# Per-expert chunk widths for the MoE expert stream, a permuted hidden layout for contiguous W2 loads, and merged gate/transposed tiles with one more weight buffer

A Trainium2 kernel in Tile, reviewed for correctness before it was run.

## The reference

~~~python
import math
import jax, jax.numpy as jnp
from jax import lax
import numpy as np
D_MODEL = 1024
BATCH = 1
SEQ = 256
DEPTH = 2
DA_HEADS = 4
DA_WIDTH = D_MODEL // 2
DA_HEAD_DIM = DA_WIDTH // (2 * DA_HEADS)
HG_HEADS = 4
HG_WIDTH = D_MODEL // 4
HG_KEY_DIM = HG_WIDTH // HG_HEADS
HG_VAL_DIM = HG_WIDTH // HG_HEADS
HG_CHUNK = 64
POOL_WINDOWS = (2, 4, 8, 16)
POOL_WIDTH = D_MODEL // 4
POOL_GROUP = POOL_WIDTH // len(POOL_WINDOWS)
D_MIX = DA_WIDTH + HG_WIDTH + POOL_WIDTH
PROJ_SIZES = (DA_WIDTH, DA_WIDTH, DA_WIDTH, HG_HEADS * HG_KEY_DIM, HG_HEADS * HG_KEY_DIM, HG_WIDTH, HG_WIDTH, POOL_WIDTH)
D_IN = sum(PROJ_SIZES)
ATTN_BLOCK = 128
ROPE_THETA = 10000.0
MASK_VALUE = -1e30
TINY = 1e-30
FFN_DIM = 11 * D_MODEL // 4
N_EXPERTS = 8
TOP_K = 2
EXPERT_DIM = 7 * D_MODEL // 2
N_DENSE = (DEPTH + 1) // 2
N_MOE = DEPTH // 2
ALPHA = (2 * DEPTH) ** 0.25
BETA = (8 * DEPTH) ** -0.25
EPS = 1e-5
kernel_name = 'hybrid_diffattn_hgrn2_pool_moe_deepnorm_adaln'
def layer_norm(x, g, b):
    xf = x.astype(jnp.float32)
    mu = jnp.mean(xf, axis=-1, keepdims=True)
    var = jnp.mean(jnp.square(xf - mu), axis=-1, keepdims=True)
    return ((xf - mu) * lax.rsqrt(var + EPS)).astype(x.dtype) * g + b
def rms_norm(x, g):
    xf = x.astype(jnp.float32)
    return (xf * lax.rsqrt(jnp.mean(xf * xf, axis=-1, keepdims=True) + EPS)).astype(x.dtype) * g
def rotary(x, pos):
    d = x.shape[-1]
    inv_freq = 1.0 / (ROPE_THETA ** (jnp.arange(0, d, 2, dtype=jnp.float32) / d))
    ang = pos.astype(jnp.float32)[:, None] * inv_freq[None, :]
    cos = jnp.cos(ang)[None, :, None, :]
    sin = jnp.sin(ang)[None, :, None, :]
    xf = x.astype(jnp.float32)
    x1, x2 = xf[..., : d // 2], xf[..., d // 2:]
    return jnp.concatenate([x1 * cos - x2 * sin, x2 * cos + x1 * sin], axis=-1).astype(x.dtype)
def diff_attention(q, k, v, lam, lam_init, norm_g):
    B, S, NH2, d = q.shape
    H = NH2 // 2
    nblk = S // ATTN_BLOCK
    kT = k.transpose(0, 2, 1, 3)
    vT = v.transpose(0, 2, 1, 3)
    qb = (q * (d ** -0.5)).reshape(B, nblk, ATTN_BLOCK, NH2, d).transpose(1, 0, 3, 2, 4)
    key_pos = jnp.arange(S)
    def block(args):
        q_blk, start = args
        s = jnp.einsum('bnqd,bnkd->bnqk', q_blk, kT).astype(jnp.float32)
        q_pos = start + jnp.arange(ATTN_BLOCK)
        s = jnp.where(key_pos[None, :] <= q_pos[:, None], s, MASK_VALUE)
        p = jax.nn.softmax(s, axis=-1).reshape(B, H, 2, ATTN_BLOCK, S)
        a = p[:, :, 0] - lam * p[:, :, 1]
        return jnp.einsum('bhqk,bhkd->bhqd', a.astype(v.dtype), vT)
    starts = jnp.arange(nblk) * ATTN_BLOCK
    o = lax.map(block, (qb, starts))
    o = o.transpose(1, 0, 3, 2, 4).reshape(B, S, H, 2 * d)
    o = rms_norm(o, norm_g) * (1.0 - lam_init)
    return o.reshape(B, S, H * 2 * d)
def hgrn2(q, f_logit, i, g, lb, norm_g):
    B, S, H, dk = q.shape
    dv = i.shape[-1]
    C = HG_CHUNK
    nc = S // C
    zf = f_logit.astype(jnp.float32)
    lbh = lb.reshape(H, dk).astype(jnp.float32)
    f = lbh + (1.0 - lbh) * jax.nn.sigmoid(zf)
    log_f = jnp.log(jnp.maximum(f, TINY))
    key = (1.0 - lbh) * jax.nn.sigmoid(-zf)
    val = jax.nn.silu(i.astype(jnp.float32))
    qf = q.astype(jnp.float32)
    def to_chunks(t):
        return t.reshape(B, nc, C, H, t.shape[-1]).transpose(1, 0, 3, 2, 4)
    causal = jnp.tril(jnp.ones((C, C), dtype=bool))[None, None, :, :, None]
    def step(state, inp):
        qc, kc, vc, lfc = inp
        b = jnp.cumsum(lfc, axis=2)
        diff = b[:, :, :, None, :] - b[:, :, None, :, :]
        decay = jnp.where(causal, jnp.exp(jnp.where(causal, diff, 0.0)), 0.0)
        scores = jnp.sum(qc[:, :, :, None, :] * kc[:, :, None, :, :] * decay, axis=-1)
        o = jnp.einsum('bhts,bhsv->bhtv', scores, vc) + jnp.einsum('bhtk,bhkv->bhtv', qc * jnp.exp(b), state)
        b_last = b[:, :, -1:, :]
        new_state = jnp.exp(b_last[:, :, 0, :])[..., None] * state + jnp.einsum('bhsk,bhsv->bhkv', kc * jnp.exp(b_last - b), vc)
        return new_state, o
    state0 = jnp.zeros((B, H, dk, dv), jnp.float32)
    _, o = lax.scan(step, state0, (to_chunks(qf), to_chunks(key), to_chunks(val), to_chunks(log_f)))
    o = o.transpose(1, 0, 3, 2, 4).reshape(B, S, H, dv).astype(g.dtype)
    o = rms_norm(o, norm_g) * jax.nn.silu(g)
    return o.reshape(B, S, H * dv)
def multiscale_pool(u, w, scale):
    B, S, _ = u.shape
    uf = u.astype(jnp.float32)
    csum = jnp.pad(jnp.cumsum(uf, axis=1), ((0, 0), (1, 0), (0, 0)))
    t = jnp.arange(S)
    outs = []
    for gi, win in enumerate(POOL_WINDOWS):
        sl = slice(gi * POOL_GROUP, (gi + 1) * POOL_GROUP)
        cs = csum[:, :, sl]
        lo = jnp.maximum(t + 1 - win, 0)
        total = cs[:, 1:] - cs[:, lo]
        count = (t + 1 - lo).astype(jnp.float32)
        outs.append(total / count[None, :, None] - uf[:, :, sl])
    pooled = jnp.stack(outs, axis=2).astype(u.dtype)
    y = jnp.einsum('bsgc,gcd->bsgd', pooled, w)
    return y.reshape(B, S, POOL_WIDTH) * scale
def token_mixer(h, w_in, lam_qk, attn_g, lb, hg_g, pool_w, pool_scale, w_out, layer_idx, pos):
    B, S, _ = h.shape
    proj = h @ w_in
    splits = [int(v) for v in np.cumsum(PROJ_SIZES)[:-1]]
    q, k, v, hq, hf, hi, hgate, pu = jnp.split(proj, splits, axis=-1)
    q = rotary(q.reshape(B, S, 2 * DA_HEADS, DA_HEAD_DIM), pos)
    k = rotary(k.reshape(B, S, 2 * DA_HEADS, DA_HEAD_DIM), pos)
    v = v.reshape(B, S, DA_HEADS, 2 * DA_HEAD_DIM)
    lam_init = 0.8 - 0.6 * math.exp(-0.3 * layer_idx)
    lq = lam_qk.astype(jnp.float32)
    lam = jnp.exp(jnp.sum(lq[0] * lq[1])) - jnp.exp(jnp.sum(lq[2] * lq[3])) + lam_init
    a = diff_attention(q, k, v, lam, lam_init, attn_g)
    r = hgrn2(hq.reshape(B, S, HG_HEADS, HG_KEY_DIM), hf.reshape(B, S, HG_HEADS, HG_KEY_DIM),
              hi.reshape(B, S, HG_HEADS, HG_VAL_DIM), hgate.reshape(B, S, HG_HEADS, HG_VAL_DIM), lb, hg_g)
    p = multiscale_pool(pu, pool_w, pool_scale)
    return jnp.concatenate([a, r, p], axis=-1) @ w_out
def swiglu(h, w1, w3, w2):
    return (jax.nn.silu(h @ w1) * (h @ w3)) @ w2
def moe_ffn(h, router_w, w1, w3, w2):
    logits = (h @ router_w).astype(jnp.float32)
    top_v, top_i = lax.top_k(logits, TOP_K)
    gates = jax.nn.softmax(top_v, axis=-1)
    combine = jnp.sum(jax.nn.one_hot(top_i, N_EXPERTS, dtype=jnp.float32) * gates[..., None], axis=-2)
    y = jnp.zeros_like(h)
    for e in range(N_EXPERTS):
        y = y + combine[..., e:e + 1].astype(h.dtype) * swiglu(h, w1[e], w3[e], w2[e])
    return y
def setup_inputs(seed: int = 0) -> dict:
    key = jax.random.key(seed)
    ks = jax.random.split(key, 24)
    D = D_MODEL
    def nrm(k, shape, std):
        return jax.random.normal(k, shape, jnp.float32) * std
    return {
        'x': nrm(ks[0], (BATCH, SEQ, D), 1.0),
        'c': nrm(ks[1], (BATCH, D), 1.0),
        'w_ada': nrm(ks[2], (DEPTH, D, 6 * D), 0.1 * D ** -0.5),
        'b_ada': nrm(ks[3], (DEPTH, 6 * D), 0.02),
        'w_in': nrm(ks[4], (DEPTH, D, D_IN), D ** -0.5),
        'lam_qk': nrm(ks[5], (DEPTH, 4, DA_HEAD_DIM), 0.1),
        'attn_norm_g': 1.0 + nrm(ks[6], (DEPTH, 2 * DA_HEAD_DIM), 0.02),
        'hg_lb_logits': nrm(ks[7], (DEPTH, HG_HEADS * HG_KEY_DIM), 0.5),
        'hg_norm_g': 1.0 + nrm(ks[8], (DEPTH, HG_VAL_DIM), 0.02),
        'pool_w': nrm(ks[9], (DEPTH, len(POOL_WINDOWS), POOL_GROUP, POOL_GROUP), POOL_GROUP ** -0.5),
        'pool_scale': 1.0 + nrm(ks[10], (DEPTH, POOL_WIDTH), 0.02),
        'w_out': nrm(ks[11], (DEPTH, D_MIX, D), BETA * D_MIX ** -0.5),
        'ln1_g': 1.0 + nrm(ks[12], (DEPTH, D), 0.02),
        'ln1_b': nrm(ks[13], (DEPTH, D), 0.02),
        'ln2_g': 1.0 + nrm(ks[14], (DEPTH, D), 0.02),
        'ln2_b': nrm(ks[15], (DEPTH, D), 0.02),
        'ffn_w1': nrm(ks[16], (N_DENSE, D, FFN_DIM), D ** -0.5),
        'ffn_w3': nrm(ks[17], (N_DENSE, D, FFN_DIM), D ** -0.5),
        'ffn_w2': nrm(ks[18], (N_DENSE, FFN_DIM, D), BETA * FFN_DIM ** -0.5),
        'router_w': nrm(ks[19], (N_MOE, D, N_EXPERTS), D ** -0.5),
        'exp_w1': nrm(ks[20], (N_MOE, N_EXPERTS, D, EXPERT_DIM), D ** -0.5),
        'exp_w3': nrm(ks[21], (N_MOE, N_EXPERTS, D, EXPERT_DIM), D ** -0.5),
        'exp_w2': nrm(ks[22], (N_MOE, N_EXPERTS, EXPERT_DIM, D), BETA * EXPERT_DIM ** -0.5),
    }
def reference(x, c, w_ada, b_ada, w_in, lam_qk, attn_norm_g, hg_lb_logits, hg_norm_g, pool_w, pool_scale,
              w_out, ln1_g, ln1_b, ln2_g, ln2_b, ffn_w1, ffn_w3, ffn_w2, router_w, exp_w1, exp_w3, exp_w2):
    S = x.shape[1]
    pos = jnp.arange(S)
    P = jax.nn.softmax(hg_lb_logits.astype(jnp.float32), axis=0)
    lbs = jnp.cumsum(P, axis=0) - P[0:1]
    cond = jax.nn.silu(c)
    for l in range(DEPTH):
        mod = (cond @ w_ada[l] + b_ada[l])[:, None, :]
        sh1, sc1, g1, sh2, sc2, g2 = jnp.split(mod, 6, axis=-1)
        h = x * (1.0 + sc1) + sh1
        m = token_mixer(h, w_in[l], lam_qk[l], attn_norm_g[l], lbs[l], hg_norm_g[l], pool_w[l], pool_scale[l],
                        w_out[l], l, pos)
        x = layer_norm(ALPHA * x + (1.0 + g1) * m, ln1_g[l], ln1_b[l])
        h = x * (1.0 + sc2) + sh2
        if l % 2 == 0:
            f = swiglu(h, ffn_w1[l // 2], ffn_w3[l // 2], ffn_w2[l // 2])
        else:
            f = moe_ffn(h, router_w[l // 2], exp_w1[l // 2], exp_w3[l // 2], exp_w2[l // 2])
        x = layer_norm(ALPHA * x + (1.0 + g2) * f, ln2_g[l], ln2_b[l])
    return x
_drawn_inputs = setup_inputs
def setup_inputs(seed=0):
    import zlib
    import numpy as np
    out = dict(_drawn_inputs(seed))
    spreads = {}
    factors = {'attn_norm_g': 5.911, 'hg_norm_g': 8.0, 'pool_scale': 5.558}
    for name, (base, spread) in spreads.items():
        noise = np.random.default_rng([zlib.crc32(name.encode()), seed]).standard_normal(out[name].shape)
        drawn = base * np.exp(spread * noise) if base else spread * noise
        out[name] = __import__('jax').numpy.asarray(drawn.astype(out[name].dtype))
    for name, factor in factors.items():
        out[name] = (out[name] * factor).astype(out[name].dtype)
    return out
~~~

## The kernel before

This version passed the check below.

Parts that the change does not touch are left out, as marked.

~~~python
import math
from contextlib import ExitStack
import numpy as np
import concourse.bass as bass
import concourse.tile as tile
from concourse import mybir
from concourse._compat import with_exitstack
from concourse.bass import ds
F32 = mybir.dt.float32
F32R = mybir.dt.float32r
BF16 = mybir.dt.bfloat16
U8 = mybir.dt.uint8
I32 = mybir.dt.int32
AF = mybir.ActivationFunctionType
ALU = mybir.AluOpType
AX = mybir.AxisListType
PSUM = bass.MemoryType.PSUM
E = mybir.EngineType
P = 128
D = 1024
T = 256
NB = T // P
KD = D // P
DEPTH = 2
HEADS = 4
FFN = 2816
NE = 8
EDIM = 3584
ALPHA = (2 * DEPTH) ** 0.25
EPS = 1e-5
TINY = 1e-30
LNC = 2.0 ** -50
MASKV = -1e30
LEVELS = (1, 2, 4, 8, 16, 32, 64, 128)
WINDOWS = (2, 4, 8, 16)
RAW, XRAW = 5, 11
HL, RT = 4, 6
LSUB = ("dpp", "dpp", "dp")
BG = (0, 1, 0, 1)
TURNS = ((10, 19, 20), (8, 12, 16, 19, 20))
ORDER = "paprar"
OUTORDER = ((0,), (1,), (3, 2))
NEND = (384, 256)
OUTS = ((0, 1), (1, 1), (0, 0), (1, 0))
C_ID, C_IOTA, C_TRI, C_E8, C_AT, C_CAP, C_BEF, C_ROW, C_PERSIST = 0, 128, 256, 384, 392, 400, 408, 472, 480
H_C, H_ROWS, H_END = C_PERSIST, C_PERSIST + 8, C_PERSIST + 264
R_ATT, R_PS, R_HG, R_LN = 0, 2, 6, 8
C_LEV, C_MASK, C_ROT, C_MH, C_POOL = 480, 1376, 1504, 1760, 2912
C_END = 4448
RANKS = (7, 6, 0, 5, 1, 4, 3, 2)
GROUPS = ((64, 32), (128, 32), (32,), (128,), (32,), (64,), (64,), (32,))
CAPS = tuple(sum(g) for g in GROUPS)
CHUNKS = ((0, 1024), (1024, 1024), (2048, 1024), (3072, 512))
TURNOVER = "02020202414414717717353535356666"
STREAM = [(int(v), TURNOVER[:i].count(v)) for i, v in enumerate(TURNOVER)]
BATCHES = ((0,), (2,), (4, 1), (7, 3), (5, 6))
WIDEST = max(sum(CAPS[v] for v in vs) for vs in BATCHES)
OVER = 6
def _consts():
    c = np.zeros((P, C_END), np.float32)
    i = np.arange(P)
    c[:, C_ID:C_ID + P] = np.eye(P)
    c[:, C_IOTA:C_IOTA + P] = i[None, :]
    c[:, C_TRI:C_TRI + P] = i[:, None] < i[None, :]
    c[:, C_E8:C_E8 + NE] = np.arange(NE)[None, :]
    c[:, C_BEF:C_BEF + NE * NE] = (np.arange(NE)[None, :] < np.arange(NE)[:, None]).reshape(1, -1)
    c[:, C_AT:C_AT + NE] = np.array(RANKS)[None, :]
    c[:, C_CAP:C_CAP + NE] = np.array(CAPS)[None, :]
    q = i // 32
    for n, m in enumerate((q % 2 == 0, q % 2 == 1, q < 2, q >= 2, i % 32 == 0)):
        c[:, C_ROW + n] = m
    c[:, C_MASK:C_MASK + P] = np.where(i[None, :] > i[:, None], np.float32(MASKV), 0)
    inv = (np.float32(1.0) / (np.float32(10000.0) ** (np.arange(0, 64, 2, dtype=np.float32) / np.float32(64)))).astype(np.float32)
    ang = np.arange(T, dtype=np.float32)[:, None] * inv[None, :]
    cos, sin = np.cos(ang).astype(np.float32), np.sin(ang).astype(np.float32)
    for b in range(NB):
        s = slice(b * P, (b + 1) * P)
        c[:, C_ROT + b * 128:C_ROT + b * 128 + 128] = np.concatenate([cos[s], cos[s], -sin[s], sin[s]], 1)
    for n, B in enumerate(LEVELS[:-1]):
        t, u = i[None, :], i[:, None]
        mid = (t // (2 * B)) * 2 * B + B
# ... lines 82 to 87 left out
    t = np.arange(T)
    for g, w in enumerate(WINDOWS):
        lo = np.maximum(t + 1 - w, 0)
        cnt = (t + 1 - lo).astype(np.float32)
# ... lines 92 to 96 left out
def vw(ap, dims):
    return bass.AP(tensor=ap.tensor, offset=ap.offset, ap=[list(ap.ap[0])] + [list(d) for d in dims])
def bcast_rows(ap_1d, n, offset=0):
    return bass.AP(tensor=ap_1d.tensor, offset=ap_1d.offset + offset, ap=[[0, P], [1, n]])
@with_exitstack
def trunk(ctx, tc, x, w_ada, b_ada, w_in, pool_w, w_out, ln1_g, ln1_b, ln2_g, ln2_b, ffn_w1, ffn_w3, ffn_w2,
          router_w, exp_w1, exp_w3, exp_w2, head, wide, cst, out):
    nc = tc.nc
    mm, tr = nc.tensor.matmul, nc.tensor.transpose
    act = nc.scalar.activation
    V, G = nc.vector, nc.gpsimd
    def tl(pool, shape, dt, tag, bufs=None):
        return pool.tile(shape, dt, name=tag, tag=tag, bufs=bufs)
    per = ctx.enter_context(tc.tile_pool(name="per", bufs=1))
    rawp = ctx.enter_context(tc.tile_pool(name="rawp", bufs=RAW))
    pre = ctx.enter_context(ExitStack())
    psp = pre.enter_context(tc.tile_pool(name="psp", bufs=2, space=PSUM))
    pp = pre.enter_context(tc.tile_pool(name="pp", bufs=1))
    mixs = ctx.enter_context(ExitStack())
    wp = mixs.enter_context(tc.tile_pool(name="wp", bufs=1, side="right"))
    mx = mixs.enter_context(tc.tile_pool(name="mx", bufs=1, side="right"))
# ... lines 118 to 133 left out
    hl = {"x": 0, "i": 0, "s": 0, "ph": 0}
    def raw_tile(dt=F32):
        if hl["x"]:
            hl["i"] = (hl["i"] + 1) % (RAW + XRAW)
            if hl["i"] >= RAW:
                return tl(pe, [P, 2048], dt, "raw", bufs=XRAW)
        return tl(rawp, [P, 2048], dt, "raw", bufs=RAW)
    def raw_half(src):
        r = raw_tile()
        n = src.shape[1] * src.shape[2]
        v = r[:, :n].rearrange("p (k f) -> p k f", k=src.shape[1])
        nc.sync.dma_start(v, src)
        return r, v, n
    def raw_piece(w, r0, nr, c0, n):
        return raw_half(w[ds(r0, nr), c0:c0 + n].rearrange("(k p) f -> p k f", p=P))[1]
    def split_half(src):
        r, v, n = raw_half(src)
        kk = src.shape[1] // 2
        m = n // 2
        parts = []
        for i in range(2):
            h, l = (tl(wp, [P, 1024], F32R, t_, bufs=HL)[:, :m] for t_ in ("wh", "wl"))
            ri = r[:, i * m:(i + 1) * m]
            pat = LSUB[hl["ph"]]
            hl["s"] += 1
            eng = pat[hl["s"] % len(pat)] == "p"
            hl["act"] = act(h, ri, AF.Copy)
            hl["sub", eng] = (G if eng else V).tensor_tensor(l, ri, h.bitcast(F32), op=ALU.subtract)
            parts.append((i * kk, kk, h.rearrange("p (k f) -> p k f", k=kk), l.rearrange("p (k f) -> p k f", k=kk)))
        return parts
    def piece(w, r0, nr, c0, n):
        return split_half(w[ds(r0, nr), c0:c0 + n].rearrange("(k p) f -> p k f", p=P))
    def col_half(w, c0, n, h, r0=0):
        return piece(w, r0 + h * 512, 512, c0, n)
    def row_half(w, r0):
        return piece(w, r0, 256, 0, D)
    x_t = [tl(per, [P, D], F32, f"x{b}") for b in range(NB)]
    cp = tl(per, [P, H_ROWS], F32, "cp")
    nc.sync.dma_start(cp, head[:, :H_ROWS])
    rows = t1()
    nc.sync.dma_start(rows, head[:, H_ROWS:])
# ... lines 175 to 189 left out
    LN = {}
# ... lines 191 to 199 left out
    G.memset(brow, 0.0)
    def ada_load(l, c0):
        src = w_ada[l][:, c0:c0 + 512].rearrange("(p k) f -> p k f", k=KD)
        return [raw_half(src[:, 4 * h:4 * h + 4, :])[1] for h in range(2)]
# ... lines 204 to 230 left out
    AB = {(l, s): (tl(per, [P, KD], F32, f"A{l}{s}"), tl(per, [P, KD], F32, f"B{l}{s}"))
          for l in range(DEPTH) for s in range(2)}
    def affine_half(l, sub, gk, bk, hf):
        A, B = AB[l, sub]
# ... lines 235 to 247 left out
    class Act:
        def __init__(self, n=2):
            self.h = [None] * n
            self.l = [None] * n
        def new(self, i):
            self.h[i], self.l[i] = rt(), rt()
        def H(self, k, s):
# ... lines 255 to 267 left out
    def both_to_hT(AB_, dst, hf, jp, ps=None):
        A, B = AB_
# ... lines 270 to 276 left out
    def to_hT(src, AB_, dst, b, hf, after=None, ps=None):
        A, B = AB_
# ... lines 279 to 288 left out
        return last
    def acc3(ps, lH, lL, rH, rL, ks, first, last):
        n = len(ks)
        for i, (a, w) in enumerate(ks):
# ... lines 293 to 358 left out
    def mixer(l, hT, inputs=None):
        W = w_in[l]
        def proj(c0, n, ps, apart=False):
            ps += [ps_a() for _ in range(NB)]
            pieces = [(0, lambda: piece(W, 0, D, c0, n))] if n == 256 else [(4 * h, lambda h=h: col_half(W, c0, n, h)) for h in range(2)]
            for h, load in pieces:
# ... lines 365 to 367 left out
                for k0, kk, wH, wL in ws:
                    for b in range(NB):
                        part(ps[b], n, b, h + k0, kk, wH, wL)
                    yield
        def part(ps, n, b, k0, kk, wH, wL):
            bs = slice(b * P, (b + 1) * P)
            acc3(ps[:, :n], lambda k: hT.H(k, bs), lambda k: hT.L(k, bs), lambda k: wH[:, k, :], lambda k: wL[:, k, :],
# ... lines 375 to 548 left out
        S = [tl(mx, [P, 4, P], F32, f"S{b}") for b in range(NB)]
        SX = tl(mx, [P, 4, P], F32, "SX")
# ... lines 551 to 559 left out
        def levels(g):
            X = []
            for pr in range(2):
# ... lines 563 to 572 left out
                E_ = tl(mx, [P, 2, T], F32, "E", bufs=2)
# ... lines 574 to 576 left out
                for lv in range(2):
                    B = LEVELS[2 * g + lv]
# ... lines 579 to 728 left out
    def resid_norm(b, halves, gate):
        st = resid(b, halves, gate)
        norm(x_t[b], *row_stats(x_t[b], st=st))
        return x_t[b]
    def norm_to_hT(acc, gate, AB_, hT, together):
        for b in range(NB):
            resid_norm(b, acc[b], gate)
# ... lines 736 to 744 left out
    def ln_rows(g, b_, l, alloc):
# ... lines 746 to 750 left out
        return t_
    def new_x(gb):
        for b in range(NB):
            for a, op in zip(gb, (ALU.mult, ALU.add)):
                slow.append(lambda b=b, a=a, op=op: G.tensor_tensor(x_t[b], x_t[b], a, op=op))
    def queue_mod(l, sub, gk, bk):
# ... lines 757 to 760 left out
        for hf in range(2):
            for which in (sub * 3 + 1, sub * 3):
                bg.append(lambda which=which, hf=hf: go(which, hf))
    def queue_gate(l, which):
        box = []
        for hf in range(2):
            def go(hf=hf):
                if not box:
                    box.append(t4())
                ada_gate_half(l, which, box[0], hf)
            bg.append(go)
        return box
    hT = Act()
    def first_load(hf):
        raws = [ada_load(0, which * D + hf * 512) for which in (1, 0)]
        if hf == 0:
            for b in range(NB):
                nc.sync.dma_start(x_t[b], x[0, b * P:(b + 1) * P, :])
        return raws
    first_ps = []
    def first_turn(hf):
        hT.new(hf)
        first_ps[:] = [both_turned(hf, jp, ps_c()) for jp in range(2)]
    def first_sums(hf, i, raws, between=None):
# ... lines 785 to 788 left out
    def first_apply(hf):
        affine_half(0, 0, None, None, hf)
        for jp in range(2):
            both_to_hT(AB[0, 0], hT, hf, jp, first_ps[jp])
    first_input = first_load, first_sums, first_turn, first_apply
    gate1 = queue_gate(0, 2)
    queue_mod(0, 1, LN["g1", 0], LN["b1", 0])
    acc = mixer(0, hT, first_input)
    background(9)
    gb = ln_rows(ln1_g, ln1_b, 0, t4)
    hT = Act()
    for hf in range(2):
        hT.new(hf)
    norm_to_hT(acc, gate1[0], AB[0, 1], hT, True)
    new_x(gb)
    hl["ph"] = 1
    gate2 = queue_gate(0, 5)
# ... lines 806 to 810 left out
    f0, downs = 0, []
    for fc, n in enumerate(widths):
        nj = n // P
        pu = [(ps_b, ps_c)[j % 2]() for j in range(nj)]
        for wi, w in enumerate((ffn_w1, ffn_w3)):
            if fc and wi:
                background()
            for h in range(2):
                for k0, kk, wH, wL in col_half(w[0], f0, n, h):
                    for j in range(nj):
                        js = slice(j * P, (j + 1) * P)
                        o_ = pu[j][:, wi * T:(wi + 1) * T]
                        for k in range(kk):
                            mm(o_, wH[:, k, js], hT.H(4 * h + k0 + k, full), start=h + k0 + k == 0, stop=False)
                            mm(o_, wH[:, k, js], hT.L(4 * h + k0 + k, full), start=False, stop=False)
                        for k in range(kk):
                            mm(o_, wL[:, k, js], hT.H(4 * h + k0 + k, full), start=False, stop=4 * h + k0 + k == KD - 1)
        aside()
        gt_ = Act(1)
        if fc % 2:
            gt_.h[0], gt_.l[0] = (tl(mx, [P, 4, T], F32R, "X", bufs=3) for _ in range(2))
        else:
            gt_.new(0)
        for j in range(nj):
            s = t1()
            act(s, pu[j][:, :T], AF.Silu)
            V.tensor_mul(s, s, pu[j][:, T:])
            split_to(s, gt_.h[0][:, j, :], gt_.l[0][:, j, :])
        def down(fc=fc, nj=nj, f0=f0, gt_=gt_):
            end = fc == len(widths) - 1
            ws = [(2 * q + w[0],) + w[2:] for q in range(nj // 2) for w in row_half(ffn_w2[0], f0 + q * 256)]
            for part in ([ws] if end else [[w] for w in ws]):
                for b in range(NB):
                    bs = slice(b * P, (b + 1) * P)
                    for hf in range(2):
                        cs = slice(hf * 512, hf * 512 + 512)
                        for j, wH, wL in part:
                            acc3(yacc[b][hf], lambda k: gt_.H(k, bs), lambda k: gt_.L(k, bs),
                                 lambda k: wH[:, k, cs], lambda k: wL[:, k, cs], [(j, 0)],
                                 fc + j == 0, end and j == nj - 1)
        downs.append(down)
        if fc:
            downs.pop(0)()
        f0 += n
    downs.pop(0)()
    background(9)
    gb = ln_rows(ln2_g, ln2_b, 0, t4)
    hT = Act()
    for hf in range(2):
        hT.new(hf)
    norm_to_hT(yacc, gate2[0], AB[1, 0], hT, False)
    new_x(gb)
    hl["ph"] = 2
    gate1_ = queue_gate(1, 2)
    queue_mod(1, 1, LN["g1", 1], LN["b1", 1])
    gate2 = queue_gate(1, 5)
    acc = mixer(1, hT)
    background(9)
    rw = tl(per, [P, KD, NE], F32, "rw")
    nc.sync.dma_start(rw, router_w[0].rearrange("(k p) e -> p k e", p=P))
    W1, W3, W2 = (w[0].rearrange("e a b -> (e a) b") for w in (exp_w1, exp_w3, exp_w2))
    def up_pieces(e, W, ci):
        c0, n = CHUNKS[ci]
        kk = 2048 // n
        for k0 in range(0, KD, kk):
            yield k0, kk, raw_piece(W, e * D + k0 * P, kk * P, c0, n)
    def down_pieces(e, ci):
        c0, n = CHUNKS[ci]
        for q in range(n // 256):
            yield raw_piece(W2, e * EDIM + c0 + q * 256, 256, 0, D)
    ups = [up_pieces(0, W, 0) for W in (W1, W3)]
    early = [[p_ for _, p_ in zip(range(n), u)] for n, u in zip((4, RAW - 4), ups)]
    mixs.close()
    pe = ctx.enter_context(tc.tile_pool(name="pe", bufs=1, side="right"))
    hl["x"], hl["i"] = XRAW, RAW - 1
    rts = ctx.enter_context(ExitStack())
    rp = rts.enter_context(tc.tile_pool(name="rp", bufs=1, side="right"))
    g2 = tl(pe, [P, D], F32, "g2")
    early[1] += ups[1]
    early_down = list(down_pieces(0, 0))
    xa = []
    A1, B1 = AB[1, 1]
    e3 = [P, NB, NE]
    def sm(shape, tag, dt=F32):
        return tl(pe, shape, dt, tag)
    rwA, rwB = (tl(rp, [P, KD, NE], F32, t_) for t_ in ("rwA", "rwB"))
    V.tensor_mul(rwA, rw, A1[:, :, None].to_broadcast([P, KD, NE]))
    V.tensor_mul(rwB, rw, B1[:, :, None].to_broadcast([P, KD, NE]))
    sums = sm([P, 2, NE], "sums")
    psum_ = ps_c()
    for n, w in enumerate((rwA, rwB)):
        mm(psum_[:, n * 64:n * 64 + 64], ones, w.rearrange("p k e -> p (k e)"), start=True, stop=True)
    V.reduce_sum(sums, psum_[:, :128].rearrange("p (n k e) -> p n e k", n=2, k=KD), axis=AX.X)
    V.tensor_scalar_mul(sums[:, 0, :], sums[:, 0, :], -1.0)
    hT = tl(rp, [P, KD, T], F32, "hT32")
    lgp = ps_c()
    lg = sm(e3, "lg")
    moments = []
    for b in range(NB):
        z = x_t[b]
        bs = slice(b * P, (b + 1) * P)
        st = resid(b, acc[b], gate1_[0])
        for hf in range(2):
            ps = ps_b()
            for j in range(4):
                k = hf * 4 + j
                tr(ps[:, j * P:(j + 1) * P], z[:, k * P:(k + 1) * P], ident)
            act(hT[:, hf * 4:hf * 4 + 4, bs], ps.rearrange("p (a t) -> p a t", a=4), AF.Copy)
            for k in range(hf * 4, hf * 4 + 4):
                mm(lgp[:, b * NE:(b + 1) * NE], hT[:, k, bs], rwA[:, k, :], start=k == 0, stop=k == KD - 1)
        mu, rs = row_stats(z, st=st)
        norm(z, mu, rs)
        moments.append((mu, rs))
    for b, (mu, rs) in enumerate(moments):
        V.scalar_tensor_tensor(lg[:, b, :], sums[:, 0, :], mu, lgp[:, b * NE:(b + 1) * NE], op0=ALU.mult, op1=ALU.add)
        V.scalar_tensor_tensor(lg[:, b, :], lg[:, b, :], rs, sums[:, 1, :], op0=ALU.mult, op1=ALU.add)
    act(g2, gate2[0], AF.Copy)
    def first_max(vals, vmax, onehot, tmp, imin):
        V.reduce_max(vmax, vals, axis=AX.X)
        V.tensor_tensor(tmp, vals, vmax.to_broadcast([P, NE]), op=ALU.is_equal)
        V.scalar_tensor_tensor(tmp, e8, -float(NE), tmp, op0=ALU.add, op1=ALU.mult)
        V.tensor_reduce(imin, tmp, axis=AX.X, op=ALU.min)
        V.tensor_scalar_add(imin, imin, float(NE))
        V.tensor_tensor(onehot, e8, imin.to_broadcast([P, NE]), op=ALU.is_equal)
# ... lines 935 to 937 left out
    e4 = [P, NB, NE, NE]
    ab, tb = (tl(rp, e4, F32, t_) for t_ in ("above", "tied"))
    other, own = (lg[:, :, None, :].to_broadcast(e4), lg[:, :, :, None].to_broadcast(e4))
    V.tensor_tensor(tb, other, own, op=ALU.is_equal)
# ... lines 942 to 973 left out
    psU = ex.enter_context(tc.tile_pool(name="psU", bufs=5, space=PSUM))
    psX = ex.enter_context(tc.tile_pool(name="psX", bufs=3, space=PSUM))
    ep = ex.enter_context(tc.tile_pool(name="ep", bufs=1))
    def ps_x():
        return tl(psX, [P, 512], F32, "psx")
    def ps_u():
        return tl(psU, [P, 512], F32, "psu")
    g2s = {P: g2}
    for M in (64, 32):
        g2s[M] = tl(ep, [P, 512], F32, f"g2_{M}")
        for c in range(P // M):
            r, cs = slice(c * M, c * M + M), slice(c % 2 * 512, c % 2 * 512 + 512)
            G.tensor_copy(g2s[M][r], g2[r, cs])
    def gather(parts, tag):
        n = sum(g.M for g in parts)
        Sb = tl(ep, [P, NB * WIDEST], F32, "Sb")[:, :NB * n].rearrange("p (b s) -> p b s", b=NB)
        xs = tl(ep, [P, KD * WIDEST], F32, f"xs{tag % 2}")[:, :KD * n].rearrange("p (k s) -> p k s", k=KD)
        o = 0
        for g in parts:
            for b in range(NB):
                V.tensor_scalar(Sb[:, b, o:o + g.M], iota[:, :g.M], g.rk[b], g.sl[b], op0=ALU.is_equal, op1=ALU.mult)
            g.xs = xs[:, :, o:o + g.M]
            o += g.M
        GK = min(1 << (512 // n).bit_length() - 1, KD)
        for k0 in range(0, KD, GK):
            ps = ps_x()[:, :GK * n].rearrange("p (k s) -> p k s", k=GK)
            for j in range(GK):
                k = k0 + j
                for b in range(NB):
                    mm(ps[:, j, :], x_t[b][:, k * P:(k + 1) * P], Sb[:, b, :], start=b == 0, stop=b == NB - 1)
            for j in range(GK):
                k = k0 + j
                act(xs[:, k, :], ps[:, j, :], AF.Identity, bias=B1[:, k:k + 1], scale=A1[:, k:k + 1])
    class Group:
        def __init__(self, M, o, rk, sl, tag):
            self.M, self.T = M, P // M
            if o:
                r_ = tl(ep, [P, NB], F32, f"rk{tag}")
                for b in range(NB):
                    V.tensor_scalar_add(r_[:, b:b + 1], rk[b], -float(o))
                rk = [r_[:, b:b + 1] for b in range(NB)]
            self.rk, self.sl = rk, sl
            self.y = None
        def rows(self, j):
            return slice(j * self.M, j * self.M + self.M)
        def back(self, parts):
            V.tensor_mul(self.y, self.y, g2s[self.M])
            if self.M < P:
                yh, yl = parts
                act(yh, self.y, AF.Copy)
                V.tensor_sub(yl, self.y, yh.bitcast(F32))
            Sg = tl(ep, [P, NB, P], F32, "Sg")
            for b in range(NB):
                V.tensor_scalar(Sg[:, b].rearrange("p (a s) -> p a s", s=self.M),
                                iota[:, None, :self.M].to_broadcast([P, self.T, self.M]), self.rk[b], self.sl[b],
                                op0=ALU.is_equal, op1=ALU.mult)
            pt = ps_x()
            for b in range(NB):
                tr(pt[:, b * P:(b + 1) * P], Sg[:, b, :], ident)
            ptv = pt[:, :NB * P].rearrange("p (b t) -> p b t", b=NB)
            if self.M == P:
                ST = tl(ep, [P, NB, P], F32, "STw")
                act(ST, ptv, AF.Copy)
                self.pairs = [[(ST, self.y[:, hf * 512:hf * 512 + 512])] for hf in range(2)]
                return
            self.pairs = []
            for hf in range(2):
                ST = tl(ep, [P, NB, P], F32R, "ST", bufs=4)
                m = C_ROW + hf + (2 if self.M == 64 else 0)
                act(ST, ptv, AF.Copy, scale=cp[:, m:m + 1])
                self.pairs.append([(ST, yh), (ST, yl)])
    class Part:
        def __init__(self, group, n):
            self.of, self.M, self.T, self.rows = group, group.M, group.T, group.rows
            self.F = n // self.T
            self.u = []
            self.g = tl(ep, [P, self.F], F32, "g" if self.M < P else "gb", bufs=2 if self.M < P else 1)
        def banks(self, wi):
            if 2 * self.F <= 512:
                if wi == 0:
                    self.u.append(ps_u())
                return [self.u[0][:, wi * self.F:(wi + 1) * self.F]]
            new = [ps_u() for _ in range(self.F // 512)]
            self.u += new
            return new
        def up(self, out, wv, k0, kk):
            for k in range(kk):
                for s_, ps in enumerate(out):
                    w = min(self.F, 512)
                    for j in range(self.T):
                        o = j * self.F + s_ * 512
                        mm(ps[self.rows(j)], self.of.xs[:, k0 + k, :], wv[:, k, o:o + w], start=k0 + k == 0, stop=k0 + k == KD - 1)
        def gate(self, wi, out):
            shared = 2 * self.F <= 512
            if wi == 0:
                self.first = out
            if wi == (1 if shared else 0):
                for s_, ps in enumerate(self.first):
                    act(self.g[:, s_ * 512:s_ * 512 + min(512, self.F)], ps, AF.Silu)
            if wi == 1:
                for s_, ps in enumerate(out):
                    g = self.g[:, s_ * 512:s_ * 512 + min(512, self.F)]
                    V.tensor_mul(g, g, ps)
        def turn(self):
            nb = self.F // P
            self.gT = tl(ep, [P, nb, P], F32, "gT" if self.M < P else "gTb", bufs=2 if self.M < P else 1)
            for b0 in range(0, nb, 4):
                m = min(4, nb - b0)
                pt = ps_x()[:, :m * P]
                for b in range(m):
                    tr(pt[:, b * P:(b + 1) * P], self.g[:, (b0 + b) * P:(b0 + b + 1) * P], ident)
                act(self.gT[:, b0:b0 + m, :], pt.rearrange("p (b s) -> p b s", b=m), AF.Copy)
        def down(self, q, wv, R):
            if q == 0:
                self.py = [ps_x() for _ in range(2 if self.M == P else 1)]
            nb = self.F // P
            for i in range(2):
                r = 2 * q + i
                j, b = divmod(r, nb)
                for hf in range(2):
                    c = (r % 2) * 2 + hf if self.M == 32 else hf if self.M == 64 else 0
                    seq = r // 2 if self.M == 32 else r
                    n = R // 2 if self.M == 32 else R
                    ps = self.py[hf if self.M == P else 0]
                    mm(ps[self.rows(c)], self.gT[:, b, self.rows(j)], wv[:, i, hf * 512:hf * 512 + 512],
                       start=seq == 0, stop=seq == n - 1)
        def keep(self):
            first = self.of.y is None
            if first:
                self.of.y = tl(ep, [P, 512 * len(self.py)], F32, "y" if self.M < P else "yb", bufs=3 if self.M < P else 1)
            for n, ps in enumerate(self.py):
                y = self.of.y[:, n * 512:n * 512 + 512]
                if first:
                    V.tensor_copy(y, ps)
                else:
                    V.tensor_add(y, y, ps)
    class Chunk:
        def __init__(self, e, groups, ci, first=()):
            self.e, self.ci = e, ci
            n = CHUNKS[ci][1]
            self.parts = [Part(g, n) for g in groups]
            for wi, W in enumerate((W1, W3)):
                outs = [g.banks(wi) for g in self.parts]
                for k0, kk, wv in (first.pop(0) if first else up_pieces(e, W, ci)):
                    for g, o in zip(self.parts, outs):
                        g.up(o, wv, k0, kk)
                for g, o in zip(self.parts, outs):
                    g.gate(wi, o)
        def turn(self):
            for g in self.parts:
                g.turn()
        def down(self, pieces=None):
            for q, wv in enumerate(pieces or down_pieces(self.e, self.ci)):
                for g in self.parts:
                    g.down(q, wv, CHUNKS[self.ci][1] // P)
            for g in self.parts:
                g.keep()
    def scatter(groups, wcol):
        yp = raw_tile(F32R) if min(g.M for g in groups) < P else None
        for n, g in enumerate(groups):
            g.back([yp[:, (2 * n + i) * 512:(2 * n + i) * 512 + 512] for i in range(2)] if g.M < P else None)
        for b in range(NB):
            for hf in range(2):
                cs = slice(hf * 512, hf * 512 + 512)
                ps = ps_x()
                pairs = [p_ for g in groups for p_ in g.pairs[hf]]
                for i, (ST, y) in enumerate(pairs):
                    mm(ps, ST[:, b, :], y, start=i == 0, stop=i == len(pairs) - 1)
                V.scalar_tensor_tensor(xa[b][:, cs], ps, wcol[b], xa[b][:, cs], op0=ALU.mult, op1=ALU.add)
    of = {}
    def prepare(v):
        if v in of:
            return
        i, vs = next((i, vs) for i, vs in enumerate(BATCHES) if v in vs)
        for w in vs:
            slots(w)
        gather([g for w in vs for g in of[w]], i)
    def slots(v):
        o, groups = 0, []
        for n, M in enumerate(GROUPS[v]):
            groups.append(Group(M, o, colsof(rankP, v), colsof(selP, v), f"{v}_{n}"))
            o += M
        of[v] = groups
    def x_rows():
        gr = raw_tile()
        xs = tl(pe, [P, NB, D], F32, "xa")
        xa.extend(xs[:, b, :] for b in range(NB))
        for i, a in enumerate((ln1_g, ln1_b)):
            nc.sync.dma_start(gr[:, i * D:(i + 1) * D], bcast_rows(a, D, D))
        for b in range(NB):
            G.tensor_tensor(xa[b], x_t[b], gr[:, :D], op=ALU.mult)
# ... lines 1165 to 1186 left out
    Mv = sm(grid, "Mv")
    pos = sm([P, NE], "pos")
    V.tensor_tensor(Mv, key[:, :, None].to_broadcast(grid), key[:, None, :].to_broadcast(grid), op=ALU.is_gt)
    V.reduce_sum(pos, Mv, axis=AX.X)
    at = cp[:, C_AT:C_AT + NE]
    V.tensor_tensor(Mv, at[:, :, None].to_broadcast(grid), pos[:, None, :].to_broadcast(grid), op=ALU.is_equal)
    idv = sm([P, NE], "idv")
    idi = sm([P, NE], "idi", I32)
    idg = tl(pe, grid, F32, "pickt")
    V.tensor_tensor(idg, Mv, e8[:, None, :].to_broadcast(grid), op=ALU.mult)
    V.reduce_sum(idv, idg, axis=AX.X)
    V.tensor_copy(idi, idv)
    eid = [0] + [nc.sync.value_load(idi[0:1, v:v + 1], min_val=1, max_val=NE - 1) for v in range(1, NE)]
    allP = sm([P, 7, NE], "allP")
    e5 = [P, 7, NE, NE]
    q = tl(ep, [P, 1024], F32, "gb")[:, :7 * NE * NE].rearrange("p (a b c) -> p a b c", a=7, b=NE)
    V.tensor_tensor(q, all7[:, :, None, :].to_broadcast(e5), Mv[:, None].to_broadcast(e5), op=ALU.mult)
    V.reduce_sum(allP, q, axis=AX.X)
    rankP, selP, cwP = allP[:, 0:3], allP[:, 3:5], allP[:, 5:7]
    past = sm([P, NE], "past")
    capn = sm([P, NE], "capn")
    V.tensor_copy(capn, cp[:, C_CAP:C_CAP + NE])
    V.tensor_sub(past, rankP[:, 2, :], capn)
    def most_past():
        num = sm([P, 1], "num")
        n = sm([P, 1], "n_past", I32)
        V.reduce_max(num, past, axis=AX.X)
        V.tensor_scalar_max(num, num, 0.0)
        V.tensor_copy(n, num)
        return n
    n_past = most_past()
    waiting = []
    def follow():
        while waiting:
            ch, v, last, pieces = waiting.pop(0)
            ch.down(pieces)
            if last:
                scatter(of[v], colsof(cwP, v))
    for n, (v, ci) in enumerate(STREAM):
        ch = Chunk(eid[v], of[v], ci, early)
        if n == 0:
            prepare(STREAM[1][0])
        follow()
        ch.turn()
        waiting.append((ch, v, ci == len(CHUNKS) - 1, None if n else early_down))
        if n == 1:
            x_rows()
        if n + 2 < len(STREAM):
            prepare(STREAM[n + 2][0])
    def last_rows():
        r = raw_tile()
        for i, a in enumerate((ln2_g, ln2_b)):
            nc.sync.dma_start(r[:, i * D:(i + 1) * D], bcast_rows(a, D, D))
        return r[:, :D], r[:, D:]
    any_past = nc.values_load(n_past[0:1, 0:1], min_val=0, max_val=T)
    gb = last_rows()
    follow()
    def overflow():
        e2 = sm([P, NE], "e2")
        ohv = sm([P, NE], "ohv")
        first_max(past, sm([P, 1], "v1"), ohv, e2, sm([P, 1], "s1"))
        V.scalar_tensor_tensor(past, ohv, -float(P), past, op0=ALU.mult, op1=ALU.add)
        ide = sm([P, 2], "ide")
        for n, arr in enumerate((idv, capn)):
            V.tensor_mul(e2, ohv, arr)
            V.reduce_sum(ide[:, n:n + 1], e2, axis=AX.X)
        V.scalar_tensor_tensor(capn, ohv, float(P), capn, op0=ALU.mult, op1=ALU.add)
        cl = sm([P, 3, NB], "ovc")
        for n, arr in enumerate((rankP, selP, cwP)):
            for b in range(NB):
                V.tensor_mul(e2, ohv, arr[:, b, :])
                V.reduce_sum(cl[:, n, b:b + 1], e2, axis=AX.X)
        V.tensor_sub(cl[:, 0, :], cl[:, 0, :], ide[:, 1:2].to_broadcast([P, NB]))
        ei = sm([P, 1], "ei", I32)
        V.tensor_copy(ei, ide[:, 0:1])
        e = nc.sync.value_load(ei[0:1, 0:1], min_val=0, max_val=NE - 1)
        gs = [Group(P, 0, *([cl[:, n, b:b + 1] for b in range(NB)] for n in range(2)), "over")]
        gather(gs, 0)
        for ci in range(len(CHUNKS)):
            ch = Chunk(e, gs, ci)
            ch.turn()
            ch.down()
        scatter(gs, [cl[:, 2, b:b + 1] for b in range(NB)])
    final = [(sm([P, 2], f"mv{b}"), sm([P, 1], f"rs{b}"), sm([P, 1], f"off{b}")) for b in range(NB)]
    def finish(gb):
        done = []
        def next_(op, *a, **k):
            with (tc.issue_after(done[-1].ins) if done else ExitStack()):
                done.append(op(*a, **k))
        zt = raw_tile()
        for b in range(NB):
            mv, rs, off = final[b]
            row_stats(xa[b], mv, rs)
            V.scalar_tensor_tensor(off, mv[:, 0:1], -1.0, rs, op0=ALU.mult, op1=ALU.mult)
        for b in range(NB):
            a, z, n = xa[b], zt[:, b * D:(b + 1) * D], NEND[b]
            mv, rs, off = final[b]
            if n:
                act(z[:, :n], a[:, :n], AF.Identity, bias=off, scale=rs)
                G.tensor_tensor(z[:, :n], z[:, :n], gb[0][:, :n], op=ALU.mult)
                G.tensor_tensor(z[:, :n], z[:, :n], gb[1][:, :n], op=ALU.add)
            next_(V.scalar_tensor_tensor, z[:, n:], a[:, n:], mv[:, 0:1], gb[0][:, n:], op0=ALU.subtract, op1=ALU.mult)
            next_(V.scalar_tensor_tensor, z[:, n:], z[:, n:], rs, gb[1][:, n:], op0=ALU.mult, op1=ALU.add)
        for b, h in OUTS:
            n = NEND[b]
            cs = slice(n, D) if h else slice(0, n)
            if cs.stop > cs.start:
                nc.sync.dma_start(out[0, b * P:(b + 1) * P, cs], zt[:, b * D + cs.start:b * D + cs.stop])
    def overflows(i, n):
        with tc.If(n > 0):
# ... lines 1297 to 1299 left out
            if i == 0:
                finish(last_rows())
    finish(gb)
    overflows(0, any_past)
_INS = ['x', 'w_ada', 'b_ada', 'w_in', 'pool_w', 'w_out', 'ln1_g', 'ln1_b', 'ln2_g', 'ln2_b', 'ffn_w1', 'ffn_w3',
        'ffn_w2', 'router_w', 'exp_w1', 'exp_w3', 'exp_w2']
def _arrays(inputs):
# ... lines 1307 to 1309 left out
    head[:, :C_PERSIST] = cst[:, :C_PERSIST]
    head[:, H_C:H_ROWS] = a["c"].reshape(P, KD)
    rows = [a["attn_norm_g"], a["pool_scale"].reshape(4, P)]
    rows.append(np.concatenate([a["hg_norm_g"], a["hg_norm_g"]], 1))
    rows += [a[n].reshape(16, P) for n in ("ln1_g", "ln1_b", "ln2_g", "ln2_b")]
    head[:72, H_ROWS:H_ROWS + P] = np.concatenate(rows, 0)
    head[:96, H_ROWS + P:] = a["b_ada"].reshape(96, P)
    wide = np.concatenate([a["hg_lb_logits"].reshape(-1), a["lam_qk"].reshape(-1)])
    return [(n, a[n]) for n in _INS] + [("head", head), ("wide", wide), ("cst", cst)]
def kernel(**inputs):
# ... lines 1320 to 1323 left out
    for name, a in _arrays(inputs):
        arrays[f"in_{name}_dram"] = a
        args.append(nc.dram_tensor(f"in_{name}_dram", a.shape, mybir.dt.from_np(a.dtype), kind="ExternalInput").ap())
    args.append(nc.dram_tensor("out_0_dram", (1, T, D), F32, kind="ExternalOutput").ap())
# ... lines 1328 to 1332 left out
~~~

## The change

Experts with at most 64 slots stream their weights in two wide chunks instead of four narrow ones, so each weight row moves in longer runs. The down weights are read with two consecutive rows per partition, which makes every DMA row 8 KiB contiguous. To match, the up projection and the transposes address the hidden dimension as (partition, column tile, row). The gate and transposed tiles become one shared tile each, and the router's transposed activations move into a raw weight slot. The space freed pays for a twelfth extra raw buffer.

~~~diff
--- before.py
+++ after.py
@@ -32,9 +32,9 @@
 LNC = 2.0 ** -50
 MASKV = -1e30
 LEVELS = (1, 2, 4, 8, 16, 32, 64, 128)
 WINDOWS = (2, 4, 8, 16)
-RAW, XRAW = 5, 11
+RAW, XRAW = 5, 12
 HL, RT = 4, 6
 LSUB = ("dpp", "dpp", "dp")
 BG = (0, 1, 0, 1)
 TURNS = ((10, 19, 20), (8, 12, 16, 19, 20))
@@ -49,14 +49,17 @@
 C_END = 4448
 RANKS = (7, 6, 0, 5, 1, 4, 3, 2)
 GROUPS = ((64, 32), (128, 32), (32,), (128,), (32,), (64,), (64,), (32,))
 CAPS = tuple(sum(g) for g in GROUPS)
-CHUNKS = ((0, 1024), (1024, 1024), (2048, 1024), (3072, 512))
-TURNOVER = "02020202414414717717353535356666"
+NARROW = ((0, 1024), (1024, 1024), (2048, 1024), (3072, 512))
+WIDE = ((0, 2048), (2048, 1536))
+CHUNKS = [NARROW if c > 64 else WIDE for c in CAPS]
+TURNOVER = "0200021614141635537337"
 STREAM = [(int(v), TURNOVER[:i].count(v)) for i, v in enumerate(TURNOVER)]
-BATCHES = ((0,), (2,), (4, 1), (7, 3), (5, 6))
+BATCHES = ((0,), (2,), (4, 1), (6,), (3, 5), (7,))
 WIDEST = max(sum(CAPS[v] for v in vs) for vs in BATCHES)
 OVER = 6
+HID = max(sum(n * M // P for M in g) for g, cs in zip(GROUPS, CHUNKS) for _, n in cs)
 def _consts():
     c = np.zeros((P, C_END), np.float32)
     i = np.arange(P)
     c[:, C_ID:C_ID + P] = np.eye(P)
@@ -868,27 +871,30 @@
     background(9)
     rw = tl(per, [P, KD, NE], F32, "rw")
     nc.sync.dma_start(rw, router_w[0].rearrange("(k p) e -> p k e", p=P))
     W1, W3, W2 = (w[0].rearrange("e a b -> (e a) b") for w in (exp_w1, exp_w3, exp_w2))
-    def up_pieces(e, W, ci):
-        c0, n = CHUNKS[ci]
+    def up_pieces(e, W, chunk):
+        c0, n = chunk
         kk = 2048 // n
         for k0 in range(0, KD, kk):
             yield k0, kk, raw_piece(W, e * D + k0 * P, kk * P, c0, n)
-    def down_pieces(e, ci):
-        c0, n = CHUNKS[ci]
+    def down_pieces(e, chunk):
+        c0, n = chunk
+        rows_ = W2[ds(e * EDIM + c0, n), :].rearrange("(p q k) f -> p q (k f)", p=P, k=2)
         for q in range(n // 256):
-            yield raw_piece(W2, e * EDIM + c0 + q * 256, 256, 0, D)
-    ups = [up_pieces(0, W, 0) for W in (W1, W3)]
+            r = raw_tile()
+            nc.sync.dma_start(r, rows_[:, q, :])
+            yield r.rearrange("p (k f) -> p k f", k=2)
+    ups = [up_pieces(0, W, CHUNKS[0][0]) for W in (W1, W3)]
     early = [[p_ for _, p_ in zip(range(n), u)] for n, u in zip((4, RAW - 4), ups)]
     mixs.close()
     pe = ctx.enter_context(tc.tile_pool(name="pe", bufs=1, side="right"))
     hl["x"], hl["i"] = XRAW, RAW - 1
     rts = ctx.enter_context(ExitStack())
     rp = rts.enter_context(tc.tile_pool(name="rp", bufs=1, side="right"))
     g2 = tl(pe, [P, D], F32, "g2")
     early[1] += ups[1]
-    early_down = list(down_pieces(0, 0))
+    early_down = list(down_pieces(0, CHUNKS[0][0]))
     xa = []
     A1, B1 = AB[1, 1]
     e3 = [P, NB, NE]
     def sm(shape, tag, dt=F32):
@@ -901,9 +907,9 @@
     for n, w in enumerate((rwA, rwB)):
         mm(psum_[:, n * 64:n * 64 + 64], ones, w.rearrange("p k e -> p (k e)"), start=True, stop=True)
     V.reduce_sum(sums, psum_[:, :128].rearrange("p (n k e) -> p n e k", n=2, k=KD), axis=AX.X)
     V.tensor_scalar_mul(sums[:, 0, :], sums[:, 0, :], -1.0)
-    hT = tl(rp, [P, KD, T], F32, "hT32")
+    hT = raw_tile().rearrange("p (k t) -> p k t", k=KD)
     lgp = ps_c()
     lg = sm(e3, "lg")
     moments = []
     for b in range(NB):
@@ -1042,55 +1048,64 @@
                 m = C_ROW + hf + (2 if self.M == 64 else 0)
                 act(ST, ptv, AF.Copy, scale=cp[:, m:m + 1])
                 self.pairs.append([(ST, yh), (ST, yl)])
     class Part:
-        def __init__(self, group, n):
+        def __init__(self, group, n, hid, o):
             self.of, self.M, self.T, self.rows = group, group.M, group.T, group.rows
             self.F = n // self.T
+            self.nb = self.F // P
+            self.s = -(-self.F // 512)
+            self.w = self.F // self.s
             self.u = []
-            self.g = tl(ep, [P, self.F], F32, "g" if self.M < P else "gb", bufs=2 if self.M < P else 1)
+            self.o = o
+            self.g = hid[:, o:o + self.F]
         def banks(self, wi):
             if 2 * self.F <= 512:
                 if wi == 0:
                     self.u.append(ps_u())
                 return [self.u[0][:, wi * self.F:(wi + 1) * self.F]]
-            new = [ps_u() for _ in range(self.F // 512)]
+            new = [ps_u()[:, :self.w] for _ in range(self.s)]
             self.u += new
             return new
         def up(self, out, wv, k0, kk):
+            nb, n = self.nb, P // self.s
             for k in range(kk):
+                at = dict(start=k0 + k == 0, stop=k0 + k == KD - 1)
+                parts = wv[:, k, :].rearrange("q (p t r) -> q t p r", t=self.T, r=nb)
                 for s_, ps in enumerate(out):
-                    w = min(self.F, 512)
+                    if self.T == 1:
+                        mm(ps, self.of.xs[:, k0 + k, :], wv[:, k, s_ * self.w:(s_ + 1) * self.w], **at)
+                        continue
                     for j in range(self.T):
-                        o = j * self.F + s_ * 512
-                        mm(ps[self.rows(j)], self.of.xs[:, k0 + k, :], wv[:, k, o:o + w], start=k0 + k == 0, stop=k0 + k == KD - 1)
+                        mm(ps[self.rows(j)].rearrange("m (p r) -> m p r", r=nb), self.of.xs[:, k0 + k, :],
+                           parts[:, j, s_ * n:s_ * n + n, :], **at)
         def gate(self, wi, out):
             shared = 2 * self.F <= 512
             if wi == 0:
                 self.first = out
             if wi == (1 if shared else 0):
                 for s_, ps in enumerate(self.first):
-                    act(self.g[:, s_ * 512:s_ * 512 + min(512, self.F)], ps, AF.Silu)
+                    act(self.g[:, s_ * self.w:(s_ + 1) * self.w], ps, AF.Silu)
             if wi == 1:
                 for s_, ps in enumerate(out):
-                    g = self.g[:, s_ * 512:s_ * 512 + min(512, self.F)]
+                    g = self.g[:, s_ * self.w:(s_ + 1) * self.w]
                     V.tensor_mul(g, g, ps)
-        def turn(self):
-            nb = self.F // P
-            self.gT = tl(ep, [P, nb, P], F32, "gT" if self.M < P else "gTb", bufs=2 if self.M < P else 1)
+        def turn(self, hid):
+            nb = self.nb
+            g = self.g.rearrange("q (p r) -> q r p", r=nb)
+            self.gT = hid[:, self.o:self.o + self.F].rearrange("p (b s) -> p b s", s=P)
             for b0 in range(0, nb, 4):
                 m = min(4, nb - b0)
                 pt = ps_x()[:, :m * P]
                 for b in range(m):
-                    tr(pt[:, b * P:(b + 1) * P], self.g[:, (b0 + b) * P:(b0 + b + 1) * P], ident)
+                    tr(pt[:, b * P:(b + 1) * P], g[:, b0 + b, :], ident)
                 act(self.gT[:, b0:b0 + m, :], pt.rearrange("p (b s) -> p b s", b=m), AF.Copy)
         def down(self, q, wv, R):
             if q == 0:
                 self.py = [ps_x() for _ in range(2 if self.M == P else 1)]
-            nb = self.F // P
             for i in range(2):
                 r = 2 * q + i
-                j, b = divmod(r, nb)
+                j, b = divmod(r, self.nb)
                 for hf in range(2):
                     c = (r % 2) * 2 + hf if self.M == 32 else hf if self.M == 64 else 0
                     seq = r // 2 if self.M == 32 else r
                     n = R // 2 if self.M == 32 else R
@@ -1107,26 +1122,31 @@
                     V.tensor_copy(y, ps)
                 else:
                     V.tensor_add(y, y, ps)
     class Chunk:
-        def __init__(self, e, groups, ci, first=()):
-            self.e, self.ci = e, ci
-            n = CHUNKS[ci][1]
-            self.parts = [Part(g, n) for g in groups]
+        def __init__(self, e, groups, chunk, first=()):
+            self.e, self.chunk = e, chunk
+            n = chunk[1]
+            hid = tl(ep, [P, HID], F32, "g")
+            self.parts, o = [], 0
+            for g in groups:
+                self.parts.append(Part(g, n, hid, o))
+                o += n // g.T
             for wi, W in enumerate((W1, W3)):
                 outs = [g.banks(wi) for g in self.parts]
-                for k0, kk, wv in (first.pop(0) if first else up_pieces(e, W, ci)):
+                for k0, kk, wv in (first.pop(0) if first else up_pieces(e, W, chunk)):
                     for g, o in zip(self.parts, outs):
                         g.up(o, wv, k0, kk)
                 for g, o in zip(self.parts, outs):
                     g.gate(wi, o)
         def turn(self):
+            hid = tl(ep, [P, HID], F32, "gT")
             for g in self.parts:
-                g.turn()
+                g.turn(hid)
         def down(self, pieces=None):
-            for q, wv in enumerate(pieces or down_pieces(self.e, self.ci)):
+            for q, wv in enumerate(pieces or down_pieces(self.e, self.chunk)):
                 for g in self.parts:
-                    g.down(q, wv, CHUNKS[self.ci][1] // P)
+                    g.down(q, wv, self.chunk[1] // P)
             for g in self.parts:
                 g.keep()
     def scatter(groups, wcol):
         yp = raw_tile(F32R) if min(g.M for g in groups) < P else None
@@ -1198,9 +1218,9 @@
     V.tensor_copy(idi, idv)
     eid = [0] + [nc.sync.value_load(idi[0:1, v:v + 1], min_val=1, max_val=NE - 1) for v in range(1, NE)]
     allP = sm([P, 7, NE], "allP")
     e5 = [P, 7, NE, NE]
-    q = tl(ep, [P, 1024], F32, "gb")[:, :7 * NE * NE].rearrange("p (a b c) -> p a b c", a=7, b=NE)
+    q = tl(ep, [P, HID], F32, "g")[:, :7 * NE * NE].rearrange("p (a b c) -> p a b c", a=7, b=NE)
     V.tensor_tensor(q, all7[:, :, None, :].to_broadcast(e5), Mv[:, None].to_broadcast(e5), op=ALU.mult)
     V.reduce_sum(allP, q, axis=AX.X)
     rankP, selP, cwP = allP[:, 0:3], allP[:, 3:5], allP[:, 5:7]
     past = sm([P, NE], "past")
@@ -1222,14 +1242,14 @@
             ch.down(pieces)
             if last:
                 scatter(of[v], colsof(cwP, v))
     for n, (v, ci) in enumerate(STREAM):
-        ch = Chunk(eid[v], of[v], ci, early)
+        ch = Chunk(eid[v], of[v], CHUNKS[v][ci], early)
         if n == 0:
             prepare(STREAM[1][0])
         follow()
         ch.turn()
-        waiting.append((ch, v, ci == len(CHUNKS) - 1, None if n else early_down))
+        waiting.append((ch, v, ci == len(CHUNKS[v]) - 1, None if n else early_down))
         if n == 1:
             x_rows()
         if n + 2 < len(STREAM):
             prepare(STREAM[n + 2][0])
@@ -1261,10 +1281,10 @@
         V.tensor_copy(ei, ide[:, 0:1])
         e = nc.sync.value_load(ei[0:1, 0:1], min_val=0, max_val=NE - 1)
         gs = [Group(P, 0, *([cl[:, n, b:b + 1] for b in range(NB)] for n in range(2)), "over")]
         gather(gs, 0)
-        for ci in range(len(CHUNKS)):
-            ch = Chunk(e, gs, ci)
+        for chunk in NARROW:
+            ch = Chunk(e, gs, chunk)
             ch.turn()
             ch.down()
         scatter(gs, [cl[:, 2, b:b + 1] for b in range(NB)])
     final = [(sm([P, 2], f"mv{b}"), sm([P, 1], f"rs{b}"), sm([P, 1], f"off{b}")) for b in range(NB)]
~~~

## The check

The check is the build for the chip, then a run in the instruction-level simulator with its race detector on. The run must end, and the outputs must be finite and agree with the reference within bounds. The ways it can end:

A. it passes
B. a data race: two accesses to the same memory (SBUF, PSUM or DRAM) that nothing orders, a PSUM bank conflict among them
C. a semaphore race: a wait that different increments can meet, or an increment or clear that is not ordered with a wait and can change what the wait sees
D. deadlock or hang: instructions wait on each other for ever, whether the build finds the cycle, the simulator stops, or the run times out
E. NaN or inf turns up in an output or on the way
F. wrong values: finite, but they differ from the reference by more than the check allows
G. a read of memory that was never written or still holds another tile's data, or an access out of bounds
H. the build refuses the kernel: no space, an operand or instruction that the hardware rules do not allow, or a check of the builder such as low-precision accumulation
I. the chip stops the program with an error

## The review, before the run

**Hidden-index layout (largest risk of wrong values).**
- `down_pieces` puts W2 row `c0 + p*R + 2q + k` on partition p, with R = n/128. `down` takes `r = 2*q + i` and splits it as `divmod(r, self.nb)`, so it needs `gT[p, b, rows(j)]` to hold hidden `p*R + j*nb + b`.
- `up` reads `"q (p t r) -> q t p r"`, so row group j, column `p*nb + r` holds hidden `p*T*nb + j*nb + r`. Since T*nb = R, this agrees.
- `turn` reads `"q (p r) -> q r p"`, so `g[:, b, :]` takes columns `p*nb + b` and the transpose puts p on partitions. This agrees too.
- For T == 1 the plain column order is already `p*nb + r`.

**Widths.**
- M=64: F = 1024, 768, 512, 256 give s = 2, 2, 1, 1 and w = 512, 384, 512, 256.
- M=32: F = 512, 384, 256, 128, all s = 1.
- M=128: F = 1024 and 512.
- `n = P // self.s` times nb equals w everywhere; for F=768, 64*6 = 384. No matmul exceeds 512 columns.
- `turn` with nb = 6 or 3 makes blocks of 4+2 or 3.
- `up_pieces` with n=1536 gives kk = 1, within a raw tile.

**Stream order.** `TURNOVER` holds 0, 1 and 3 four times and the others twice, matching NARROW and WIDE. The last-chunk test uses `len(CHUNKS[v]) - 1`.

**Gather buffers `xs0`/`xs1`.**
- Batch (4,1) is gathered at the end of n=4, after expert 0's last `up`.
- Batch (6) follows at n=5, after expert 2's last.
- Batch (3,5) follows at n=12, after expert 1's last.
- Batch (7) follows at n=16; expert 6 ended at n=13.
- WIDEST stays 192.

**`y`, 3 slots.** Expert 0's two plus expert 2's make 3. Later experts 1, 6 and 4 make 3, with expert 4's first `keep` at n=10. `yb` passes from 1 (scattered at n=13) to 3 (n=15).

**`g` and `gT`, one slot each.**
- `g` lives from `gate` to `ch.turn()`, before the next Chunk.
- `gT` is last read in `follow()`, before the next `turn`.
- HID = 1280 comes from the (128, 32) group at n=1024. Overflow needs 1024. The early `q` use of tag "g" needs 448 columns and ends first.
- Every row and column read is written: T*M = 128 partitions.

**PSUM.**
- psU peaks at 4+1 = 5 for expert 1; wide M=64 takes 4. psX peaks at 3 in expert 1's `down`.
- Concurrent groups in one bank sit in different 32-partition quadrants. The shared gate/up bank starts its second group only after the first has finished, as before. The Trainium skill's PSUM page says a start clears bits and leaves the data.

**Raw tiles.**
- Indices 0–7 hold early ups, 8–11 early downs and 12 holds `hT`.
- Chunk 1 now loads 16 pieces while the early downs stay live, but each piece is consumed at once. In code order at most five pe slots are held at that stage.
- With at most five of the twelve `pe` slots held and first writes of one tag in code order, no slot cycle arises. `hT` is dead after the router matmuls.

**DMA.** The W2 slice reaches at most 7*3584 + 3584 = 28672 rows, in bounds. `(k f)` is contiguous because the slice spans the full width. A static index on the dynamic slice only adds an offset.

**Operands.** The strided fp32 stationary operand in `tr` and the 3-D moving operand in `mm` keep partitions in dim 0 and have matching shapes. Sums are reordered but remain fp32.

**Least trust: SBUF space.**
- In the expert stage, g/gT shrink from 16 to 10 KiB and XRAW adds 8, so the net is +2 KiB.
- Visible tiles: rawp 40, pe raws 96, g2 and xa 12, ep about 43.5, x and cp about 10. That is about 201.5 KiB, plus a few KiB of small tiles.
- The Trainium skill's SBUF page leaves about 208 KiB, so it should fit, but closely.
- In the router stage, +8 for the raw slot cancels -8 for `hT32`.

Chances: A 83, B 2, C 1, D 2, E 1, F 3, G 2, H 6, I 0.

Forecast: A

## The result

The version passed the check. It also gave the right result on a Trainium2 chip.

## Why

The version passed the check and also gave the right result on a chip. The riskiest places hold for these reasons.

**One hidden index in three places.** The new load puts W2 row `c0 + p*R + 2q + k` on partition p, with R = n/128, by `"(p q k) f -> p q (k f)"`. `up` splits the weight columns by `"q (p t r) -> q t p r"`, so row group j holds hidden unit `p*T*nb + j*nb + r` in column `p*nb + r`. `turn` picks `g[:, b0 + b, :]` from `"q (p r) -> q r p"`, which puts p on partitions. `down` uses `divmod(r, self.nb)` with `r = 2*q + i`, so `self.gT[:, b, self.rows(j)]` meets `p*R + j*nb + b` on both sides, because T*nb = R. Leaving any one of the three in the old block order would have paired hidden units with the wrong W2 rows. The values would have been finite and wrong.

**Widths that 512 does not divide.** A 1536 chunk gives F = 768 for M = 64 and F = 384 for M = 32. The new `self.s = -(-self.F // 512)` gives two banks of 384 and one of 384. The old `range(self.F // 512)` would have made one bank for 768 and none for 384.

**Chunk counts per expert.** `TURNOVER` names experts 0, 1 and 3 four times and the rest twice, as their lists in `CHUNKS` require. The last chunk is found with `len(CHUNKS[v]) - 1`. Had `len(CHUNKS) - 1` stayed, it would now be 7, since `CHUNKS` has one entry per expert. No chunk would then have met the test, and the stream would have scattered nothing.

**Single-slot `g` and `gT`.** Each trip builds `ch`, calls `follow()`, then `ch.turn()`. The previous chunk's `gT` is last read in `follow()`, before the new one is written. This chunk's `g` is last read in `turn`, before the next chunk writes its own. Calling `ch.turn()` before `follow()` would have asked for the only `gT` slot while the previous chunk's later `down` still needed it. HID is 1280, from expert 1's groups (128, 32) at n = 1024, which covers every chunk.

**Raw slots under the early down pieces.** Chunk 0's four early down pieces stay live until `follow()` on the second trip. Chunk 1, now WIDE, loads 16 up pieces before that point in code order. `raw_tile`'s counter chooses between `rawp` and `pe` and does not name a slot. Tile gives a slot at the first write, from those that are free. Eight of the twelve `pe` slots remain beside the early pieces, and each up piece is free again after its matmuls. Had slots been taken in strict rotation, pieces late in chunk 1 could have come round to the early pieces' slots, whose readers come later.

**Gather tiles and PSUM.** Each new batch overwrites `xs0` or `xs1` only after the last `up` of the experts it replaces. Each of expert 1's 1024-wide chunks needs four banks and one shared bank, which is exactly the five of `psU`.

**Space.** The build accepted the extra raw slot. The merged tiles give back 6 KiB per partition against the 8 KiB added.

**Not settled.** Nothing printed says whether the inputs made `n > 0` true, so the overflow branch with `NARROW` may be not run. The SBUF margin and the speed are not shown either, and lines left out may hold further raw tiles.

## On a chip

A simulator pass alone leaves open whether the chip's own timing and operand handling agree, for example for the strided stationary operand of the new transposes; here the chip run is reported right. This rests on the reported result and the code. Whether the overflow branch ran on the chip is not shown.

## The review in hindsight

The forecast was right. The step that decided it was the derivation that W2 rows, `up` columns and `turn` columns all name hidden unit `p*R + j*nb + b`, followed by the check that 1536-wide chunks split into 384-column banks. The slot lifetimes of `g`, `gT`, `xs` and `y` were then counted against the real trip order.

One step was thinner than it should have been. "In code order at most five pe slots are held at that stage" holds for the printed lines, but it closes the deadlock question only because slots come from whatever is free at first write. The review numbers raw tiles by `hl["i"]` just before, and that number is a pool choice, not a slot. Under strict rotation pieces late in chunk 1 could have come round to the early down pieces' slots, and the review did not say why that reading does not apply.

SBUF space was named as the place of least trust, with a total near 201.5 KiB plus small tiles. The build agreed that it fits, though how closely is not shown. The review checked the overflow branch for tile width, but did not say that a pass might not exercise it.

## What to carry to other kernels

When a contraction index is permuted to make loads contiguous, write the index that each partition and column holds at every stage and require one formula on both sides of the final matmul. When a table of chunks becomes a table per expert, recheck every length, last-item test and floor division that used the old one. When single-slot tiles replace double-buffered ones, place the last reader and the next writer in code order, trip by trip.
